# A change to a kernel

A Trainium2 kernel in Tile. Each change is traced through the code before it is run; then its result is given, and at the end why.

## The inputs

From the reference program:

~~~python
D_MODEL = 1024
BATCH = 1
SEQ = 512
DEPTH = 1
DEC_BATCH = 1
DEC_SEQ = 512
PAST_LEN = 128
N_MEM = 256
EPS = 1e-6
S5_WIDTH = D_MODEL // 2
S5_GROUP = 16
S5_GROUPS = S5_WIDTH // S5_GROUP
S5_STATE = 64
DIFF_HEADS = 4
DIFF_DH = D_MODEL // 16
DIFF_VDH = 2 * DIFF_DH
DIFF_QK_WIDTH = 2 * DIFF_HEADS * DIFF_DH
DIFF_WIDTH = DIFF_HEADS * DIFF_VDH
X_HEADS = 4
X_DH = D_MODEL // 8
X_WIDTH = X_HEADS * X_DH
BRANCH_WIDTH = D_MODEL // 2
N_BRANCH = 3
D_FF = -(-8 * D_MODEL // (3 * 256)) * 256
ROPE_THETA = 500000.0
ROPE_DIM = DIFF_DH // 4
Q_BLOCK = 128
IN_SPLITS = (S5_WIDTH,
             S5_WIDTH + DIFF_QK_WIDTH,
             S5_WIDTH + 2 * DIFF_QK_WIDTH,
             S5_WIDTH + 2 * DIFF_QK_WIDTH + DIFF_WIDTH,
             S5_WIDTH + 2 * DIFF_QK_WIDTH + DIFF_WIDTH + X_WIDTH)
IN_COLS = IN_SPLITS[-1] + N_BRANCH * D_MODEL
kernel_name = 'hybrid_s5_diffattn_memory_encoder'
~~~

The reference program's inputs, by name, type and shape:

~~~text
x_prompt: float32 [1, 512, 1024]
x_sample: float32 [1, 512, 1024]
mem_prompt: float32 [1, 256, 1024]
mem_sample: float32 [1, 256, 1024]
norm_mix: float32 [1, 1024]
norm_mem: float32 [1, 1024]
w_in: float32 [1, 1024, 5632]
s5_lambda_re: float32 [1, 2, 32, 64]
s5_lambda_im: float32 [1, 2, 32, 64]
s5_log_step: float32 [1, 2, 32]
s5_b_re: float32 [1, 2, 32, 64, 16]
s5_b_im: float32 [1, 2, 32, 64, 16]
s5_c_re: float32 [1, 2, 32, 16, 64]
s5_c_im: float32 [1, 2, 32, 16, 64]
s5_d: float32 [1, 512]
s5_w_glu: float32 [1, 512, 512]
s5_b_glu: float32 [1, 512]
diff_lambda_q1: float32 [1, 64]
diff_lambda_k1: float32 [1, 64]
diff_lambda_q2: float32 [1, 64]
diff_lambda_k2: float32 [1, 64]
diff_subln: float32 [1, 128]
w_mem_kv: float32 [1, 1024, 1024]
w_up: float32 [1, 3, 512, 1024]
w_out: float32 [1, 1024, 1024]
norm_ffn: float32 [1, 1024]
w_ffn_in: float32 [1, 1024, 5632]
w_ffn_out: float32 [1, 2816, 1024]
norm_final: float32 [1024]
~~~

## The kernel

This version passes the check below. Parts that the changes do not touch are left out, as marked.

~~~python
import math
from contextlib import ExitStack, contextmanager
import numpy as np
import concourse.bass as bass
import concourse.tile as tile
from concourse import mybir
from concourse._compat import with_exitstack
F32 = mybir.dt.float32
F32R = mybir.dt.float32r
I32 = mybir.dt.int32
AF = mybir.ActivationFunctionType
ALU = mybir.AluOpType
AX = mybir.AxisListType
PSUM = bass.MemoryType.PSUM
DRAM = bass.MemoryType.DRAM
P = 128
L = 512
DM = 1024
KD = DM // P
NS = 2
NT = NS * L
EPS = 1e-6
NMEM = 256
FF = 2816
KFF = FF // P
T = 8
NC = L // T
# ... lines 28 to 44 stand in the diff
    wp = ctx.enter_context(tc.tile_pool(name="wp", bufs=2))
    rp = ctx.enter_context(tc.tile_pool(name="rp", bufs=2))
    V.memset(rp.tile([P, 184], F32, name="pad_c", bufs=1), 0.0)
    pools = {}
    def open_tags(es, side=None, **tags):
        for tag, n in tags.items():
            pools[tag] = es.enter_context(tc.tile_pool(name=tag, bufs=n, side=side, reuse_waits="tile"))
    def open_banks(**tags):
        bank_es.close()
        for tag, n in tags.items():
            pools[tag] = bank_es.enter_context(tc.tile_pool(name=tag, bufs=n, space=PSUM, reuse_waits="tile"))
    bank_es = ExitStack()
    open_tags(ctx, ld=4)
    xp_es, phase = ExitStack(), ExitStack()
    open_tags(xp_es, side="right", xp=2 * KD)
    drp = ctx.enter_context(tc.tile_pool(name="drp", bufs=1, space=DRAM))
    def slot(tag, shape=(P, NT), dt=F32, name="sl"):
        return pools[tag].tile(list(shape), dt, tag=tag, name=name)
    def bank(tag="mm"):
        return pools[tag].tile([P, 512], F32, tag=tag, name="bk" + tag)
    def aux():
        return bank("tr")
    ident = cst.tile([P, P], F32, name="ident")
    nc.sync.dma_start(ident, a["ident"])
    vec = cst.tile([P, N_VEC], F32, name="vec")
# ... lines 70 to 72 left out
    V.memset(cst.tile([P, 8], F32, name="pad_l"), 0.0)
    epsc = cst.tile([P, 1], F32, name="epsc")
    S.activation(out=epsc, in_=onec[:, 0:1], func=AF.Copy, scale=EPS)
# ... lines 76 to 78 left out
    def split(hi, lo, src, scale=None):
        if scale is None:
            h = S.copy(hi, src)
            l_ = V.tensor_tensor(out=lo, in0=src, in1=hi.bitcast(F32), op=ALU.subtract)
        else:
            h = S.activation(out=hi, in_=src, func=AF.Copy, scale=scale)
            l_ = V.scalar_tensor_tensor(out=lo, in0=src, scalar=scale, in1=hi.bitcast(F32), op0=ALU.mult, op1=ALU.subtract)
        return h, l_
    last_w = last_s = None
    def weight(src, n=DM, tag=None):
        nonlocal last_w, last_s
        wf = wp.tile([P, DM], F32, tag="wf", name="wf")
        last_w = nc.sync.dma_start(wf[:, :n], src)
        wh, wl = (slot(tag, dt=F32R, name=n_) if tag else wp.tile([P, DM], F32R, tag=n_, name=n_) for n_ in ("wh", "wl"))
        last_s = split(wh[:, :n], wl[:, :n], wf[:, :n])
        return wh, wl
    last_mm = None
    def mm3(outs, wh, wl, xs, k, nk):
        nonlocal last_mm
        ws = slice(k * P, (k + 1) * P)
        for s, (xh, xl) in enumerate(xs):
            PE.matmul(outs[s], wh[:, ws], xh, start=(k == 0), stop=False)
            PE.matmul(outs[s], wh[:, ws], xl, start=False, stop=False)
        for s, (xh, xl) in enumerate(xs):
            last_mm = PE.matmul(outs[s], wl[:, ws], xh, start=False, stop=(k == nk - 1))
    def proj(src, hi, lo, nk=KD, seqs=(0, 1)):
        wh, wl = weight(src, nk * P)
        outs = []
        for s in seqs:
            cs = slice(s * L, (s + 1) * L)
            outs.append(bank())
            for k in range(nk):
                mm3(outs[-1:], wh, wl, [(hi[k][:, cs], lo[k][:, cs])], k, nk)
        return outs
    def sum_sq(acc, x_, first, n=L, eng=PO):
        if first:
            S.square(acc[:, :n], x_)
        else:
            sq = rp.tile([P, L], F32, tag="nsq", name="nsq", bufs=2)
            S.square(sq[:, :n], x_)
            eng.tensor_tensor(out=acc[:, :n], in0=acc[:, :n], in1=sq[:, :n], op=ALU.add)
    def new_acc():
        return rp.tile([P, L], F32, tag="acc", name="acc", bufs=2)
    def rstd(acc, n, nt=4):
        ss = aux()
# ... lines 124 to 132 stand in the diff
            PE.transpose(bc[:, t * P : (t + 1) * P], rs[:, t : t + 1].broadcast_to([P, P]), ident)
        return rs, bc
    open_banks(mm=4, tr=4)
    bD = drp.tile([3, 4, P, NT], F32, name="bD")
    gD = drp.tile([24, P, NT], F32, name="gD")
    mD = drp.tile([4, P, 2, L], F32, name="mD")
    yD = drp.tile([512, T, NS, NC], F32, name="yD")
    uD = drp.tile([512, T, NS, NC], F32, name="uD")
    kx = Ctx()
    kx.__dict__.update(tc=tc, nc=nc, a=a, slot=slot, open_tags=open_tags, aux=aux, drp=drp, ident=ident, vcol=vcol, uD=uD, yD=yD)
    s5 = s5_gen(kx)
    next(s5)
    xh = [slot("xp", dt=F32R, name=f"xh{k}") for k in range(KD)]
    xl = [slot("xp", dt=F32R, name=f"xl{k}") for k in range(KD)]
    mh = [slot("mem", [P, 2, L], F32R, f"mh{i}") for i in range(4)]
    ml = [slot("it" if i else "mem", [P, 2, L], F32R, f"ml{i}") for i in range(4)]
    def mem_part(i):
        mt_ = slot("ld", [P, 2, L], name="mt")
        nc.sync.dma_start(mt_, a["memT"][:, 2 * i : 2 * i + 2, :])
        for j in range(2):
            split(mh[i][:, j, :], ml[i][:, j, :], mt_[:, j, :], scale=vcol("norm_mem", 2 * i + j))
    def sums(src, tag="wb", ss=None, ts=range(4)):
        if ss is None:
            ss = rp.tile([P, 4], F32, tag="ss", name="ss", bufs=3)
        for t in ts:
            tk = slot(tag, [P, DM], name="tk")
            nc.sync.dma_start(tk, src[t])
            S.activation(out=tk, in_=tk, func=AF.Square, accum_out=ss[:, t : t + 1])
        return ss
    xt = [slot("su", [P, KD, L], name="xt0"), [slot("wb", [P, 2, L], name="xt1") for _ in range(4)]]
    xt = [[xt[0][:, k] for k in range(KD)], [xt[1][k // 2][:, k % 2] for k in range(KD)], xt[0], xt[1]]
    def x_load(s, ts=range(4)):
        for i in ts:
            nc.sync.dma_start(xt[2][:, 2 * i : 2 * i + 2] if s == 0 else xt[3][i], a["xT"][s, :, 2 * i : 2 * i + 2, :])
    def x_norm(s, bc, ks):
        cs = slice(s * L, (s + 1) * L)
        for k in ks:
            x_ = xt[s][k]
            V.scalar_tensor_tensor(out=x_, in0=x_, scalar=vcol("norm_mix", k), in1=bc, op0=ALU.mult, op1=ALU.mult)
            S.copy(xh[k][:, cs], x_)
            V.tensor_tensor(out=xl[k][:, cs], in0=x_, in1=xh[k].bitcast(F32)[:, cs], op=ALU.subtract)
    mhk = [mh[i // 2][:, i % 2, :] for i in range(KD)]
    mlk = [ml[i // 2][:, i % 2, :] for i in range(KD)]
    mf = None
    def mem_k(h, w):
        nonlocal mf
        o = aux()
        for i in range(KD):
            mm3([o], *w, [(mhk[i], mlk[i])], i, KD)
        if h % 2 == 0:
            mf = slot("ld", [P, 2, L], name="mf")
        S.copy(mf[:, h % 2], o)
        return mf
    ob = []
    def mem_v(c, w):
        wh, wl = w
        if c == 0:
            ob.extend(bank() for _ in range(4))
        for kk in range(2):
            kt = 2 * c + kk
            wsl = slice(kk * L, kk * L + L)
            for i in range(4):
                tk = slice(i * P, (i + 1) * P)
                PE.matmul(ob[i], mhk[kt][:, tk], wh[:, wsl], start=(kt == 0), stop=False)
                PE.matmul(ob[i], mhk[kt][:, tk], wl[:, wsl], start=False, stop=False)
                PE.matmul(ob[i], mlk[kt][:, tk], wh[:, wsl], start=False, stop=(kt == KD - 1))
    def queued():
        return tc.issue_after(last_w.ins)
    @contextmanager
    def yielding(sp):
        with tc.issue_after(sp[0].ins), tc.issue_after(sp[1].ins):
            yield
    mem_part(0)
    mw = [weight(a["w_mk"][0])]
    for i in range(1, 4):
        mem_part(i)
    mw.append(weight(a["w_mk"][1]))
    with queued():
        next(s5)
        ss0 = sums(a["xN"][0], ts=range(3))
    mem_k(0, mw[0])
    mw.append(weight(a["w_mk"][2]))
    with queued():
        sums(a["xN"][0], ss=ss0, ts=(3,))
        x_load(0, range(2))
    mf0 = mem_k(1, mw[1])
    mw.append(weight(a["w_mk"][3]))
    with queued():
        x_load(0, range(2, 4))
        ss1 = sums(a["xN"][1], ts=range(1))
    _, bc = factor(ss0, DM)
# ... lines 224 to 235 left out
    with yielding(last_s):
        x_norm(0, bc, range(6, 8))
        _, bc = factor(ss1, DM)
        x_norm(1, bc, range(2))
    mem_v(0, mw[4])
    mw.append(weight(a["w_mv"][2]))
    with yielding(last_s):
        x_norm(1, bc, range(2, 6))
    s5_from = last_s
    mem_v(1, mw[5])
    mw.append(weight(a["w_mv"][3]))
# ... lines 247 to 249 left out
    with yielding(last_s):
        x_norm(1, bc, range(6, 8))
    mem_v(2, mw[6])
    mem_v(3, mw[7])
    for s in range(NS):
        mf = slot("ld", [P, 2, L], name="mf")
        for j in range(2):
            S.copy(mf[:, j], ob[2 * s + j])
        nc.sync.dma_start(mD[2 + s], mf)
    uw = [weight(a["w_in"][t]) for t in range(2)]
    with tc.issue_after(s5_from[0].ins):
        next(s5)
    def x_of(k, s):
        return xh[k][:, s * L : (s + 1) * L], xl[k][:, s * L : (s + 1) * L]
    for t2 in range(2):
        if t2:
            uw = [weight(a["w_in"][2 + t]) for t in range(2)]
        us = [slot("ld", [P, T, NS, NC], name="ut") for _ in range(2)]
        for s in range(NS):
            for t in range(2):
                o = bank()
                for k in range(KD):
                    mm3([o], *uw[t], [x_of(k, s)], k, KD)
                S.copy(us[t][:, :, s, :], o.rearrange("p (j c) -> p j c", c=NC))
        for t in range(2):
            nc.sync.dma_start(uD[(2 * t2 + t) * P : (2 * t2 + t + 1) * P], us[t])
    todo = iter(range(24))
    def behind():
        return tc.issue_after(last_mm.ins)
    def gates(n):
        for _ in range(n):
            t = next(todo)
            o = proj(a["w_in"][20 + t], xh, xl)
            gt = slot("ld", name="gt")
            for s in range(NS):
                cs = slice(s * L, (s + 1) * L)
                S.activation(out=gt[:, cs], in_=o[s], func=AF.Tanh, scale=0.5)
            nc.sync.dma_start(gD[t], gt)
    next(s5)
    gates(NG[0])
    next(s5)
    gates(NG[1])
    with behind():
        next(s5)
    next(s5, None)
    open_tags(phase, zt=2, zy=4, zs=8)
# ... lines 296 to 298 left out
    for t in range(4):
        ut, yt = slot("zt", [P, T, NS, NC], name="zu"), slot("zy", [P, T, NS, NC], name="zy")
        nc.sync.dma_start(ut, uD[t * P : (t + 1) * P])
        nc.sync.dma_start(yt, yD[t * P : (t + 1) * P])
        V.scalar_tensor_tensor(out=yt, in0=ut, scalar=vcol("s5_d", t), in1=yt, op0=ALU.mult, op1=ALU.add)
        S.square(ut, yt)
        V.tensor_scalar(out=ut, in0=ut, scalar1=0.044715, scalar2=1.0, op0=ALU.mult, op1=ALU.add)
        V.tensor_tensor(out=ut, in0=ut, in1=yt, op=ALU.mult)
        S.activation(out=ut, in_=ut, func=AF.Tanh, scale=math.sqrt(2.0 / math.pi))
        V.scalar_tensor_tensor(out=yt, in0=ut, scalar=1.0, in1=yt, op0=ALU.add, op1=ALU.mult)
        for s in range(NS):
            split(*(z_[t][:, s * L : (s + 1) * L].rearrange("p (j c) -> p j c", j=T) for z_ in (zh, zl)), yt[:, :, s, :], scale=0.5)
        zs.append(yt)
    gates(NG[2])
    with behind():
        mrs = cst.tile([P, 4], F32, name="mrs")
        mbc = cst.tile([P, L], F32, name="mbc")
        rs_, bc = factor(sums(a["memN"], "ld"), DM)
        V.tensor_copy(mrs, rs_)
        S.copy(mbc, bc)
    bh = rp.tile([P, 4], F32, tag="bh", name="bh")
    V.tensor_scalar_mul(bh, vec[:, VEC["s5_b_glu"][0] : VEC["s5_b_glu"][0] + 4], 0.5)
    for t in range(4):
        o = proj(a["w_glu"][t], zh, zl, 4)
        sg = slot("zt", name="sg")
        for s in range(NS):
            S.activation(out=sg[:, s * L : (s + 1) * L], in_=o[s], func=AF.Tanh, scale=0.5, bias=bh[:, t : t + 1])
        for s in range(NS):
            g_ = sg[:, s * L : (s + 1) * L].rearrange("p (j c) -> p j c", j=T)
# ... lines 328 to 341 stand in the diff
    ves, mes = ExitStack(), ExitStack()
    open_tags(ves, v=4)
    open_tags(phase, mkv=8)
    lp = mes.enter_context(tc.tile_pool(name="lam", bufs=1, reuse_waits="tile"))
    lv = lp.tile([P, 4, 64], F32, tag="lv", name="lv", bufs=1)
    nc.sync.dma_start(lv, a["lamv"])
    V.tensor_tensor(out=lv[:, 0:2, :], in0=lv[:, 0:2, :], in1=lv[:, 2:4, :], op=ALU.mult)
    ld = lp.tile([P, 2], F32, tag="ld", name="ld", bufs=1)
    V.tensor_reduce(out=ld, in_=lv[:, 0:2, :], axis=AX.X, op=ALU.add)
    le = exp_small(nc, lp, ld, 2)
    nlam = cst.tile([P, 1], F32, name="nlam")
    V.tensor_scalar(out=nlam, in0=le[:, 1:2], scalar1=1.0, scalar2=-LAMBDA_INIT, op0=ALU.mult, op1=ALU.add)
    V.tensor_tensor(out=nlam, in0=nlam, in1=le[:, 0:1], op=ALU.subtract)
    g04 = cst.tile([P, 1], F32, name="g04")
    V.tensor_scalar_mul(g04, vcol("diff_subln"), 0.5 * (1.0 - LAMBDA_INIT))
    mkh, mkl, mvh, mvl = [], [], [], []
    for i in range(4):
        th, tl = slot("mkv", [P, 2, L], F32R, "mkvh"), slot("mkv", [P, 2, L], F32R, "mkvl")
        mt_ = slot("ld", [P, 2, L], name="mt")
        nc.sync.dma_start(mt_, mD[i])
        if i < 2:
            V.tensor_tensor(out=mt_, in0=mt_, in1=mbc.unsqueeze(1).broadcast_to([P, 2, L]), op=ALU.mult)
            split(th, tl, mt_)
        else:
            for j in range(2):
                split(th[:, j], tl[:, j], mt_[:, j], scale=mrs[:, 2 * i - 4 + j : 2 * i - 3 + j])
        if i < 2:
            mkh += [th[:, 0], th[:, 1]]
            mkl += [tl[:, 0], tl[:, 1]]
        else:
            mvh.append(th)
            mvl.append(tl)
    mes.close()
    open_banks(mm=2, sc=3, tr=2, oo=1)
    open_tags(phase, xT=4)
    xa = phase.enter_context(tc.tile_pool(name="xa", bufs=2, reuse_waits="tile"))
    xcol = phase.enter_context(tc.tile_pool(name="xcol", bufs=2, reuse_waits="tile"))
    res_ = ExitStack()
    rpp = res_.enter_context(tc.tile_pool(name="rope", bufs=1, side="right", reuse_waits="tile"))
    rope = []
    for nm in ("c", "s"):
# ... lines 383 to 433 stand in the diff
                PE.matmul(oo, mvh[s][:, j, hs], pTh[:, j, :], start=(j == 0), stop=False)
                PE.matmul(oo, mvh[s][:, j, hs], pTl[:, j, :], start=False, stop=False)
                PE.matmul(oo, mvl[s][:, j, hs], pTh[:, j, :], start=False, stop=(j == 1))
# ... lines 437 to 459 stand in the diff
                if is_q:
                    S.activation(out=m_[own, cs], in_=t1[own], func=AF.Copy, scale=0.125)
                    V.scalar_tensor_tensor(out=m_[other, cs], in0=t1[own], scalar=0.125, in1=m_[own, cs].bitcast(F32),
                                           op0=ALU.mult, op1=ALU.subtract)
                else:
                    S.copy(m_[own, cs], t1[own])
# ... lines 466 to 513 stand in the diff
        bh_ = [slot(tags[t], [P, NT], F32R, f"yh{t}") for t in range(4)]
        bl_ = [slot(tags[t], [P, NT], F32R, f"yl{t}") for t in range(4)]
        for t in range(4):
            yt = slot("ld", name="yt")
# ... lines 518 to 575 stand in the diff
    open_tags(tes, side="right", th0=2, tl0=2)
    ses = ExitStack()
    open_tags(ses, side="right", x1=4, xr=2, ts=1)
    x1D = drp.tile([KD, P, NT], F32, name="x1D")
    x1 = {}
    accs = [new_acc() for _ in range(NS)]
    def out_tile(m, s, w):
        cs = slice(s * L, (s + 1) * L)
        xr = slot("xr", [P, L], name="xr")
        nc.sync.dma_start(xr, a["xT"][s, :, m, :])
        ps = bank()
        for k in range(KD):
            mm3([ps], w[0], w[1], [(mgh[k][:, cs], mgl[k][:, cs])], k, KD)
        V.tensor_tensor(out=x1[m][:, cs], in0=ps, in1=xr, op=ALU.add)
        nc.sync.dma_start(x1D[m, :, cs], x1[m][:, cs])
        sum_sq(accs[s], x1[m][:, cs], m == 0)
    def operands(i):
        xa_, xb_ = x1[i], x1[i + 4]
        S.activation(out=xa_, in_=xa_, func=AF.Copy, scale=vcol("norm_ffn", i))
        V.tensor_scalar_mul(xb_, xb_, vcol("norm_ffn", i + 4))
        b11, b12, b21, b22 = xa_[:, 0:L], xa_[:, L:NT], xb_[:, 0:L], xb_[:, L:NT]
        t_ = slot("ts", [P, 4, L], name="ts")
        V.tensor_tensor(out=t_[:, 0], in0=b12, in1=b11, op=ALU.subtract)
        PO.tensor_tensor(out=t_[:, 2], in0=b22, in1=b12, op=ALU.subtract)
        V.tensor_tensor(out=t_[:, 1], in0=b22, in1=t_[:, 0], op=ALU.subtract)
        V.tensor_tensor(out=t_[:, 3], in0=b21, in1=t_[:, 1], op=ALU.subtract)
        j = i // 2
        th, tl = slot(f"th{j}", [P, 7, L], F32R, "th"), slot(f"tl{j}", [P, 7, L], F32R, "tl")
        split(th[:, 0], tl[:, 0], b11)
        split(th[:, 1:3].rearrange("p a n -> p (a n)"), tl[:, 1:3].rearrange("p a n -> p (a n)"), xb_)
        split(th[:, 3:5], tl[:, 3:5], t_[:, 0:2])
        split(th[:, 5:7], tl[:, 5:7], t_[:, 2:4])
        return th, tl
    H = 4 * P
    def weights4(i):
        a1, a2 = (wp.tile([P, DM], F32, tag="wf", name="wf") for _ in range(2))
        nc.sync.dma_start(a1, a["w_fg"][i])
        nc.sync.dma_start(a2, a["w_fu"][i])
        res = {}
        def sp(pool, src, sfx, *names):
            n = len(names) * H
            wh, wl = (pool.tile([P, DM], F32R, tag=t_ + sfx, name=t_, bufs=2) for t_ in ("wh", "wl"))
            split(wh[:, :n], wl[:, :n], src)
            for j, nm in enumerate(names):
                res[nm] = (wh[:, j * H : (j + 1) * H], wl[:, j * H : (j + 1) * H])
        sp(wp, a1, "", "A11", "A12")
        sp(wp, a2[:, H:], "", "A22")
        yield res
        s12, s34 = (slot("ws", name="ws") for _ in range(2))
        PO.tensor_tensor(out=s12[:, :H], in0=a2[:, :H], in1=a2[:, H:], op=ALU.add)
        PO.tensor_tensor(out=s12[:, H:], in0=s12[:, :H], in1=a1[:, :H], op=ALU.subtract)
        PO.tensor_tensor(out=s34[:, H:], in0=a1[:, H:], in1=s12[:, H:], op=ALU.subtract)
        PO.tensor_tensor(out=s34[:, :H], in0=a1[:, :H], in1=a2[:, :H], op=ALU.subtract)
        yield
        sp(ap2, s12, "s", "S1", "S2")
        sp(ap2, s34, "s", "S3", "S4")
        yield
    ops = []
    for i in range(3):
        for m in (i, i + 4):
            x1[m] = slot("x1", name=f"x1_{m}")
            w = weight(a["w_out"][m])
            for s in range(NS):
                out_tile(m, s, w)
        if i < 2:
            ops.append(operands(i))
    x1[3], x1[7] = slot("x1", name="x1_3"), slot("x1", name="x1_7")
    ws = [weight(a["w_out"][m]) for m in (3, 7)]
    for s in range(NS):
        for m, w in zip((3, 7), ws):
            out_tile(m, s, w)
    phase.close()
    open_tags(phase, th1=2, tl1=2, ws=2)
    w0 = weights4(0)
    res0 = next(w0)
    next(w0)
    ops.append(operands(2))
    ops.append(operands(3))
    ses.close()
    ap2 = phase.enter_context(tc.tile_pool(name="ffn", bufs=1, reuse_waits="tile"))
    next(w0)
    aD = [drp.tile([P, NT], F32, name=f"aD{i}") for i in range(KFF)]
    def product(ps, w, o, ks=range(4)):
        wh, wl = w
        for k in ks:
            th, tl = ops[k]
            ws_ = slice(k * P, (k + 1) * P)
            PE.matmul(ps, wh[:, ws_], th[:, o], start=(k == 0), stop=False)
            PE.matmul(ps, wh[:, ws_], tl[:, o], start=False, stop=False)
            PE.matmul(ps, wl[:, ws_], th[:, o], start=False, stop=(k == 3))
    SEVEN = (("A11", 0), ("S2", 4), ("A12", 1), ("S3", 5), ("S1", 3), ("A22", 6), ("S4", 2))
    def products(i, w):
        if i == 0:
            ps = [bank() for _ in range(6)]
# ... lines 670 to 674 left out
            last = bank()
            product(last, w["S4"], 2)
            yield last
        elif i == KFF - 1:
            ps = [bank() for _ in range(6)] + [aux()]
# ... lines 680 to 683 left out
        else:
            for nm, o in SEVEN:
                p_ = bank()
                product(p_, w[nm], o)
                yield p_
    for i in range(KFF):
# ... lines 690 to 695 left out
        def summed(tag, p_, other, bufs=1):
# ... lines 697 to 699 left out
        ps = products(i, w)
        p0 = next(ps)
        if i == 0:
            for s in range(NS):
                _, bc = rstd(accs[s], DM)
# ... lines 705 to 716 left out
        for s, gf, up in ((0, gf0, up0), (1, gf1, up1)):
            cs = slice(s * L, (s + 1) * L)
# ... lines 719 to 726 left out
    open_tags(phase, yo=4)
    aes = ExitStack()
    open_tags(aes, side="right", aa=14, ab=14)
    y, y2 = [], []
    def final(acc, c0, n):
        cs = slice(c0, c0 + n)
        _, bc = rstd(acc, DM, n // P)
# ... lines 734 to 739 left out
    for bi, nb in enumerate(FBLK):
# ... lines 741 to 748 left out
        last, kept = bi == len(FBLK) - 1, {}
        for parts in (((0, L),), ((L, L // 2),), ((L + L // 2, L // 2),)) if last else (((0, L), (L, L)),):
            acc = new_acc() if last else None
            for m in range(KD):
# ... lines 753 to 761 left out
                if not last:
                    wh, wl = weight(wsrc, nb * P)
                elif m in kept:
                    wh, wl = kept[m]
# ... lines 766 to 790 left out
def exp_small(nc, pool, x, n):
    V = nc.vector
# ... lines 793 to 795 left out
    V.tensor_scalar(out=xc, in0=x, scalar1=-87.0, scalar2=88.0, op0=ALU.max, op1=ALU.min)
    V.tensor_scalar(out=t, in0=xc, scalar1=1.4426950408889634, scalar2=ROUND + 127.0, op0=ALU.mult, op1=ALU.add)
    V.tensor_scalar(out=k, in0=t, scalar1=-(ROUND + 127.0), scalar2=None, op0=ALU.add)
    V.scalar_tensor_tensor(out=f, in0=k, scalar=-0.693359375, in1=xc, op0=ALU.mult, op1=ALU.add)
    V.scalar_tensor_tensor(out=f, in0=k, scalar=2.12194440e-4, in1=f, op0=ALU.mult, op1=ALU.add)
    cs = [1.0 / math.factorial(i) for i in range(1, 9)]
    V.tensor_scalar_mul(p, f, cs[7])
    for i in range(6, -1, -1):
        V.scalar_tensor_tensor(out=p, in0=p, scalar=cs[i], in1=f, op0=ALU.add, op1=ALU.mult)
    V.tensor_scalar(out=k.bitcast(I32), in0=t.bitcast(I32), scalar1=23, scalar2=None, op0=ALU.logical_shift_left)
    V.scalar_tensor_tensor(out=p, in0=p, scalar=1.0, in1=k, op0=ALU.add, op1=ALU.mult)
    V.tensor_scalar(out=t, in0=x, scalar1=-87.34, scalar2=None, op0=ALU.is_ge)
    V.tensor_tensor(out=p, in0=p, in1=t, op=ALU.mult)
    return p
def s5_gen(k):
    tc, nc, a, slot, aux, drp, ident = k.tc, k.nc, k.a, k.slot, k.aux, k.drp, k.ident
    V, S, PO, PE = nc.vector, nc.scalar, nc.gpsimd, nc.tensor
    st, pre, rt = ExitStack(), ExitStack(), ExitStack()
    k.open_tags(st, su=1)
    sp = st.enter_context(tc.tile_pool(name="s5", bufs=1, reuse_waits="tile"))
    cp = rt.enter_context(tc.tile_pool(name="s5c", bufs=1, side="right", reuse_waits="tile"))
    V.memset(cp.tile([P, 64], F32, name="pad_s"), 0.0)
    k.open_tags(rt, side="right", it=3, wb=6)
    k.open_tags(pre, mem=5)
    pp = pre.enter_context(tc.tile_pool(name="s5p", bufs=1, reuse_waits="tile"))
# ... lines 821 to 832 left out
    def sm(nm, n=G):
# ... lines 834 to 836 left out
    V.tensor_tensor(out=ea, in0=lr, in1=step, op=ALU.mult)
    V.tensor_tensor(out=th, in0=li, in1=step, op=ALU.mult)
    V.tensor_scalar(out=ea, in0=ea, scalar1=-87.0, scalar2=1.0 / 128.0, op0=ALU.max, op1=ALU.mult)
# ... lines 840 to 842 left out
        V.scalar_tensor_tensor(out=E, in0=E, scalar=1.0 / math.factorial(i), in1=ea, op0=ALU.add, op1=ALU.mult)
    for i in range(7):
        V.scalar_tensor_tensor(out=E, in0=E, scalar=2.0, in1=E, op0=ALU.add, op1=ALU.mult)
    n_, hh = sm("n_"), sm("hh")
    V.tensor_scalar(out=n_, in0=th, scalar1=1.0 / (2.0 * math.pi), scalar2=ROUND, op0=ALU.mult, op1=ALU.add)
    V.tensor_scalar(out=n_, in0=n_, scalar1=-ROUND, scalar2=None, op0=ALU.add)
# ... lines 849 to 851 left out
    V.scalar_tensor_tensor(out=hh, in0=n_, scalar=-c1, in1=th, op0=ALU.mult, op1=ALU.add)
    V.scalar_tensor_tensor(out=hh, in0=n_, scalar=-c2, in1=hh, op0=ALU.mult, op1=ALU.add)
    V.scalar_tensor_tensor(out=hh, in0=n_, scalar=-c3, in1=hh, op0=ALU.mult, op1=ALU.add)
    V.tensor_scalar_mul(hh, hh, 0.5)
    h2, sh, ch = sm("h2"), sm("sh"), sm("ch")
    V.tensor_tensor(out=h2, in0=hh, in1=hh, op=ALU.mult)
    sc = [(-1.0) ** i / math.factorial(2 * i + 1) for i in range(8)]
# ... lines 859 to 862 left out
        V.scalar_tensor_tensor(out=sh, in0=sh, scalar=sc[i], in1=h2, op0=ALU.add, op1=ALU.mult)
        V.scalar_tensor_tensor(out=ch, in0=ch, scalar=cc[i], in1=h2, op0=ALU.add, op1=ALU.mult)
    V.scalar_tensor_tensor(out=sh, in0=sh, scalar=1.0, in1=hh, op0=ALU.add, op1=ALU.mult)
    V.tensor_scalar(out=ch, in0=ch, scalar1=1.0, scalar2=None, op0=ALU.add)
    sn, cm = sm("sn"), sm("cm")
    V.scalar_tensor_tensor(out=sn, in0=sh, scalar=2.0, in1=ch, op0=ALU.mult, op1=ALU.mult)
    V.scalar_tensor_tensor(out=cm, in0=sh, scalar=-2.0, in1=sh, op0=ALU.mult, op1=ALU.mult)
# ... lines 870 to 874 left out
    V.tensor_scalar(out=cp1, in0=cm, scalar1=1.0, scalar2=None, op0=ALU.add)
    V.scalar_tensor_tensor(out=pr[:, 1, :], in0=E, scalar=1.0, in1=cp1, op0=ALU.add, op1=ALU.mult)
    V.scalar_tensor_tensor(out=pi[:, 1, :], in0=E, scalar=1.0, in1=sn, op0=ALU.add, op1=ALU.mult)
    def cmul(eng, outr, outi, ar, ai, br, bi, t1, t2):
        eng.tensor_tensor(out=t1, in0=ar, in1=br, op=ALU.mult)
        eng.tensor_tensor(out=t2, in0=ai, in1=bi, op=ALU.mult)
        eng.tensor_tensor(out=outr, in0=t1, in1=t2, op=ALU.subtract)
        eng.tensor_tensor(out=t1, in0=ar, in1=bi, op=ALU.mult)
        eng.tensor_tensor(out=t2, in0=ai, in1=br, op=ALU.mult)
        eng.tensor_tensor(out=outi, in0=t1, in1=t2, op=ALU.add)
# ... lines 885 to 893 left out
    V.tensor_tensor(out=mr, in0=E, in1=cp1, op=ALU.mult)
    V.tensor_tensor(out=mr, in0=mr, in1=cm, op=ALU.add)
    V.tensor_tensor(out=dn, in0=lr, in1=lr, op=ALU.mult)
    V.tensor_tensor(out=gi, in0=li, in1=li, op=ALU.mult)
    V.tensor_tensor(out=dn, in0=dn, in1=gi, op=ALU.add)
    V.reciprocal(dn, dn)
    cmul(V, gi, gr, pi[:, 1, :], mr, lr, li, ta[:, :G], tb[:, :G])
    V.tensor_tensor(out=gr, in0=gr, in1=dn, op=ALU.mult)
    V.tensor_tensor(out=gi, in0=gi, in1=dn, op=ALU.mult)
# ... lines 903 to 909 left out
    for (q_, x_, s_) in ((qr, xr_, pr), (qi, xi_, pi)):
# ... lines 911 to 926 left out
    def cprod(tag, ar, ai, xr, xi, sub):
        tiles = [slot(tag, [P, 8, 8 if sub else 9, 16], name=n_) for n_ in ("cxr", "cxi")]
        for o_, x1, x2, op in ((tiles[0], ar, ai, ALU.subtract if sub else ALU.add), (tiles[1], ai, ar, ALU.add if sub else ALU.subtract)):
            o_ = o_[:, :, 0:8, :]
            t1 = slot(tag, sh4, name="ct1")
# ... lines 932 to 935 left out
    def input_weights(o):
        res = []
        for w_ in cprod("it", by_group(b_r, o), by_group(b_i, o), by_token(qr, o), by_token(qi, o), True):
            w_ = w_.rearrange("p g e h -> p (g e h)")
            t_ = slot("wb", [P, 8 * P], name="wb")
            for g4 in range(2):
                tr = aux()
# ... lines 943 to 949 left out
    gD = drp.tile([G, 16, 15, 16], F32, name="gD5")
# ... lines 951 to 988 left out
    ss = st.enter_context(tc.tile_pool(name="s5s", bufs=1, reuse_waits="tile"))
    st_t = ss.tile([P, 2, G, NS, NC], F32, name="st")
    PO.memset(st_t[:, :, :, :, 0:1], 0.0)
    for o in range(4):
        for ri, w_ in enumerate(wbs[o]):
            for g4 in range(2):
                ps = aux()
# ... lines 996 to 1009 left out
    for i in range(2, NC):
        p_ = sp.tile([P, 2, G * NS], F32, tag="p_", name="p_")
        q_ = sp.tile([P, 2, G * NS], F32, tag="q_", name="q_")
        V.tensor_tensor(out=p_, in0=sv[:, :, :, i - 1], in1=l8rv, op=ALU.mult)
        V.tensor_tensor(out=q_, in0=sv[:, ::-1, :, i - 1], in1=l8iv, op=ALU.mult)
        V.tensor_tensor(out=p_, in0=p_, in1=sv[:, :, :, i], op=ALU.add)
        V.tensor_tensor(out=sv[:, :, :, i], in0=p_, in1=q_, op=ALU.add)
    yield
    rt.close()
    k.open_tags(rt, side="right", x2=2, ow=6, sy=2)
    yv = k.yD.rearrange("(g h) j s c -> j h g (s c)", h=16)
    for o in range(4):
# ... lines 1022 to 1034 left out
        for g4 in range(2):
            ps = aux()
# ... lines 1037 to 1078 left out
    a["w_in"] = _mtiles(w)
# ... lines 1080 to 1084 left out
    a["w_up"] = np.stack([_mtiles(i["w_up"][0, n]) for n in range(3)])
# ... lines 1086 to 1101 left out
    for nm in ("re", "im"):
# ... lines 1103 to 1121 left out
~~~

## The check

Each version is built for the chip and then run in the instruction-level simulator with its race detector on. The run must end, and the outputs must be finite and agree with the reference within bounds. A version can fail by a data race, a semaphore race, a deadlock, NaN or inf, wrong values, a read of memory that it has not written, or a refusal by the build. The simulator fills memory that was never written with NaN and refuses most reads of bytes that still belong to an earlier tile. Tile gives a tile its slot at its first write; tiles of one tag take their slots in the order in which the code first writes them, while other ready work may be reordered; a deadlock over slots is found when the kernel is built.

## Change 1, to the kernel above

~~~diff
--- before.py
+++ after.py
@@ -28,17 +28,24 @@
 G = 32
 FBLK = (3, 5, 7, 7)
 NG = (7, 5, 7)
-NG_X = ((0, 0), (0, 0), (0, 0), (1, 0))
-NG_D = ((0, 0, 1, 1), (0, 0, 0, 0), (0, 0, 1, 1))
-NM = (0, 3, 4)
-VPOS = (6, 8)
 ROUND = 12582912.0
 class Ctx:
     pass
+class InOrder:
+    def __init__(self, tc, eng):
+        self.tc, self.eng, self.on = tc, eng, False
+    def put(self, ins):
+        if self.on:
+            self.tc.keep_in_program_order(ins)
+        return ins
+    def matmul(self, *args, **kw):
+        return self.put(self.eng.matmul(*args, **kw))
+    def transpose(self, *args, **kw):
+        return self.put(self.eng.transpose(*args, **kw))
 @with_exitstack
 def encoder(ctx: ExitStack, tc: tile.TileContext, a, out):
     nc = tc.nc
-    V, S, PO, PE = nc.vector, nc.scalar, nc.gpsimd, nc.tensor
+    V, S, PO, PE = nc.vector, nc.scalar, nc.gpsimd, InOrder(tc, nc.tensor)
     cst = ctx.enter_context(tc.tile_pool(name="cst", bufs=1))
     edge = ctx.enter_context(tc.tile_pool(name="edge", bufs=1, side="right"))
     V.memset(edge.tile([P, 248], F32, name="pad_r"), 0.0)
@@ -124,9 +131,9 @@
         for t in range(nt):
             PE.matmul(ss[:, t : t + 1], acc[:, t * P : (t + 1) * P], onec[:, 0:1], start=(t == 0), stop=(t == nt - 1))
         return factor(ss, n, nt)
-    def factor(ss, n, nt=4):
+    def factor(ss, n, nt=4, bias=epsc):
         rs = rp.tile([P, 4], F32, tag="rs", name="rs", bufs=4)
-        S.activation(out=rs[:, :nt], in_=ss[:, :nt], func=AF.Sqrt, scale=1.0 / n, bias=epsc)
+        S.activation(out=rs[:, :nt], in_=ss[:, :nt], func=AF.Sqrt, scale=1.0 / n, bias=bias)
         V.reciprocal(rs[:, :nt], rs[:, :nt])
         bc = aux()
         for t in range(nt):
@@ -328,14 +335,16 @@
             V.scalar_tensor_tensor(out=g_, in0=g_, scalar=1.0, in1=zs[t][:, :, s, :], op0=ALU.add, op1=ALU.mult)
         nc.sync.dma_start(bD[0, t], sg)
     phase.close()
-    def softmax_parts(pool, col, sc, n, scale, nm):
+    def softmax_parts(pool, col, sc, n, scale, nm, sums=None, bufs=2):
         nb = col.tile([P, 1], F32, tag=nm + "nb", name="nb")
         V.tensor_reduce(out=nb, in_=sc, axis=AX.X, op=ALU.max, negate=True)
         if scale != 1.0:
             V.tensor_scalar_mul(nb, nb, scale)
-        e = pool.tile([P, n], F32, tag=nm + "e", name="e")
-        sm = col.tile([P, 1], F32, tag=nm + "s", name="sm")
+        e = pool.tile([P, n], F32, tag=nm + "e", name="e", bufs=bufs)
+        sm = col.tile([P, 1], F32, tag=nm + "s", name="sm") if sums is None else sums
         S.activation(out=e, in_=sc, func=AF.Exp, bias=nb, scale=scale, accum_out=sm)
+        if sums is not None:
+            return e, sm
         r = col.tile([P, 1], F32, tag=nm + "r", name="r")
         V.reciprocal(r, sm)
         return e, r
@@ -383,51 +392,103 @@
         r_ = rpp.tile([P, L], F32, tag=f"r{nm}", name=f"r{nm}")
         nc.sync.dma_start(r_, a["rope_" + nm])
         rope.append(r_)
-    def v_half(hf):
+    queue = []
+    owed = 0
+    def fill(n):
+        nonlocal owed
+        owed += n
+        while owed > 0 and queue:
+            r = next(queue[0], None)
+            if r is None:
+                queue.pop(0)
+            else:
+                owed -= r
+        if not queue:
+            owed = 0
+    def finish(g):
+        while any(g is g_ for g_ in queue):
+            fill(1)
+    def units(src, hi, lo, use, nk=KD):
+        wh, wl = weight(src, nk * P)
+        for s in range(NS):
+            cs = slice(s * L, (s + 1) * L)
+            o = bank()
+            for k in range(nk):
+                mm3([o], wh, wl, [(hi[k][:, cs], lo[k][:, cs])], k, nk)
+                if k == nk - 1:
+                    use(s, o)
+                if k % 2 == 1:
+                    yield 6
+    def gate_units():
+        t = next(todo)
+        gt = slot("ld", name="gt")
+        def use(s, o):
+            S.activation(out=gt[:, s * L : (s + 1) * L], in_=o, func=AF.Tanh, scale=0.5)
+        yield from units(a["w_in"][20 + t], xh, xl, use)
+        nc.sync.dma_start(gD[t], gt)
+    def v_units(hf, res):
         ws = [weight(a["w_v"][hf, c]) for c in range(2)]
-        res = []
         for s in range(NS):
-            ob = [bank(), bank()]
-            for kt in range(KD):
-                wh, wl = ws[kt // 4]
-                wsl = slice(kt % 4 * 256, kt % 4 * 256 + 256)
-                for i in range(4):
-                    dst = ob[i // 2][:, (i % 2) * 256 : (i % 2) * 256 + 256]
-                    tk = slice(s * L + i * P, s * L + (i + 1) * P)
-                    PE.matmul(dst, xh[kt][:, tk], wh[:, wsl], start=(kt == 0 and i % 2 == 0), stop=False)
-                    PE.matmul(dst, xh[kt][:, tk], wl[:, wsl], start=False, stop=False)
-                    PE.matmul(dst, xl[kt][:, tk], wh[:, wsl], start=False, stop=(kt == KD - 1 and i % 2 == 1))
             vh, vl = (slot("v2" if hf == 1 and s == 0 else "v", [P, 4, 256], F32R, n_) for n_ in ("vh", "vl"))
-            for t in range(4):
-                split(vh[:, t, :], vl[:, t, :], ob[t // 2][:, (t % 2) * 256 : (t % 2) * 256 + 256])
+            for i2 in range(2):
+                ob = bank()
+                for kt in range(KD):
+                    wh, wl = ws[kt // 4]
+                    wsl = slice(kt % 4 * 256, kt % 4 * 256 + 256)
+                    for i in range(2):
+                        dst = ob[:, i * 256 : i * 256 + 256]
+                        tk = slice(s * L + (2 * i2 + i) * P, s * L + (2 * i2 + i + 1) * P)
+                        PE.matmul(dst, xh[kt][:, tk], wh[:, wsl], start=(kt == 0 and i == 0), stop=False)
+                        PE.matmul(dst, xh[kt][:, tk], wl[:, wsl], start=False, stop=False)
+                        PE.matmul(dst, xl[kt][:, tk], wh[:, wsl], start=False, stop=(kt == KD - 1 and i == 1))
+                    if kt == KD - 1:
+                        split(*(v_[:, 2 * i2 : 2 * i2 + 2, :].rearrange("p t n -> p (t n)") for v_ in (vh, vl)), ob)
+                    if kt % 2 == 1:
+                        yield 6
             res.append((vh, vl))
-        return res
-    for h in range(4):
-        o = proj(a["w_in"][16 + h], xh, xl)
-        qs = []
-        for s in range(NS):
-            qh, ql = (xa.tile([P, L], F32R, tag=n_, name=n_, bufs=3) for n_ in ("qh", "ql"))
-            split(qh, ql, o[s])
-            qs.append((qh, ql))
-        for s in range(NS):
-            if 2 * h + s == VPOS[0]:
-                vv = v_half(0)
+    qs = {}
+    def xq_units(h):
+        def use(s, o):
+            qs[h, s] = tuple(xa.tile([P, L], F32R, tag=n_, name=n_, bufs=3) for n_ in ("qh", "ql"))
+            split(*qs[h, s], o)
+        return units(a["w_in"][16 + h], xh, xl, use)
+    v0, v1, dq0 = [], [], {}
+    for _ in xq_units(0):
+        pass
+    xq = {h: xq_units(h) for h in range(1, 4)}
+    queue += [xq[1], gate_units(), xq[2], xq[3], v_units(0, v0), units(a["w_in"][4], xh, xl, dq0.__setitem__)]
+    PE.on = True
+    steps = [(h, s, lt) for h in range(4) for s in range(NS) for lt in range(4)]
+    es, pT = {}, {}
+    AHEAD = 2
+    for i in range(-AHEAD, len(steps) + 1):
+        if i + AHEAD < len(steps):
+            h, s, lt = steps[i + AHEAD]
+            if h and s == lt == 0:
+                finish(xq[h])
             ms = slice(s * NMEM, (s + 1) * NMEM)
-            pTh = slot("xT", [P, 2, L], F32R, "xpTh")
-            pTl = slot("xT", [P, 2, L], F32R, "xpTl")
-            for lt in range(4):
-                qh, ql = (q_[:, lt * P : (lt + 1) * P] for q_ in qs[s])
-                sc = bank("sc")
-                PE.matmul(sc[:, :NMEM], qh, mkh[h][:, ms], start=True, stop=False)
-                PE.matmul(sc[:, :NMEM], qh, mkl[h][:, ms], start=False, stop=False)
-                PE.matmul(sc[:, :NMEM], ql, mkh[h][:, ms], start=False, stop=True)
-                e, r = softmax_parts(xa, xcol, sc[:, :NMEM], NMEM, P ** -0.5, "x")
-                V.tensor_scalar_mul(e, e, r)
-                tr = aux()
-                for j in range(2):
-                    PE.transpose(tr[:, j * P : (j + 1) * P], e[:, j * P : (j + 1) * P], ident)
-                split(pTh[:, :, lt * P : (lt + 1) * P], pTl[:, :, lt * P : (lt + 1) * P],
-                      tr[:, : 2 * P].rearrange("p (j q) -> p j q", j=2))
+            qh, ql = (q_[:, lt * P : (lt + 1) * P] for q_ in qs[h, s])
+            sc = bank("sc")
+            PE.matmul(sc[:, :NMEM], qh, mkh[h][:, ms], start=True, stop=False)
+            PE.matmul(sc[:, :NMEM], qh, mkl[h][:, ms], start=False, stop=False)
+            PE.matmul(sc[:, :NMEM], ql, mkh[h][:, ms], start=False, stop=True)
+            e, r = softmax_parts(xa, xcol, sc[:, :NMEM], NMEM, P ** -0.5, "x", bufs=3)
+            V.tensor_scalar_mul(e, e, r)
+            es[i + AHEAD] = e
+        fill(5)
+        if 0 <= i < len(steps):
+            h, s, lt = steps[i]
+            if lt == 0:
+                pT[h, s] = tuple(slot("xT", [P, 2, L], F32R, n_) for n_ in ("xpTh", "xpTl"))
+            e = es.pop(i)
+            tr = aux()
+            for j in range(2):
+                PE.transpose(tr[:, j * P : (j + 1) * P], e[:, j * P : (j + 1) * P], ident)
+            split(*(p_[:, :, lt * P : (lt + 1) * P] for p_ in pT[h, s]), tr[:, : 2 * P].rearrange("p (j q) -> p j q", j=2))
+        fill(5)
+        if i > 0 and steps[i - 1][2] == 3:
+            h, s, _ = steps[i - 1]
+            pTh, pTl = pT.pop((h, s))
             oo = bank("oo")
             hs = slice(h * P, (h + 1) * P)
             for j in range(2):
@@ -437,23 +498,23 @@
             osb = xa.tile([P, L], F32, tag="osb", name="xosb", bufs=1)
             S.copy(osb, oo)
             nc.sync.dma_start(bD[2, h, :, s * L : (s + 1) * L], osb)
-            gates(NG_X[h][s])
+    while queue:
+        fill(6)
     phase.close()
-    open_tags(phase, v2=2, qk=8, pT=4)
+    open_tags(phase, v2=2, qk=12, pT=4)
     ap_ = phase.enter_context(tc.tile_pool(name="att", bufs=2, reuse_waits="tile"))
     acol = phase.enter_context(tc.tile_pool(name="acol", bufs=2, reuse_waits="tile"))
     mask = [(i + 8) if i < 8 else (i - 8 if i < 16 else i) for i in range(32)]
     LO, HI = slice(0, 64), slice(64, P)
-    def qk_tile(mt, is_q):
-        o = proj(a["w_in"][mt], xh, xl)
+    def rotated(is_q):
         m0, m1 = (slot("qk", [P, NT], F32R, n_) for n_ in ("m0", "m1"))
         kl = (None, None) if is_q else tuple(slot("qk", [P, NT], F32R, n_) for n_ in ("l0", "l1"))
-        for s in range(NS):
+        def use(s, o):
             cs = slice(s * L, (s + 1) * L)
             t1 = ap_.tile([P, L], F32, tag="t1", name="t1", bufs=1)
-            V.tensor_tensor(out=t1, in0=o[s], in1=rope[0], op=ALU.mult)
+            V.tensor_tensor(out=t1, in0=o, in1=rope[0], op=ALU.mult)
             t2 = ap_.tile([P, L], F32, tag="t2", name="t2", bufs=1)
-            V.stream_shuffle(t2, o[s], mask)
+            V.stream_shuffle(t2, o, mask)
             PO.tensor_tensor(out=t2, in0=t2, in1=rope[1], op=ALU.mult)
             PO.tensor_tensor(out=t1, in0=t1, in1=t2, op=ALU.add)
             for m_, l_, own, other in ((m0, kl[0], LO, HI), (m1, kl[1], HI, LO)):
@@ -466,48 +527,11 @@
                     nc.sync.dma_start(m_[other, cs].bitcast(F32), m_[own, cs].bitcast(F32))
                     V.tensor_tensor(out=l_[own, cs], in0=t1[own], in1=m_[own, cs].bitcast(F32), op=ALU.subtract)
                     nc.sync.dma_start(l_[other, cs].bitcast(F32), l_[own, cs].bitcast(F32))
-        return (m0, m1) if is_q else (m0, m1, *kl)
-    def attend(h, s, q, kk, v):
-        cs = slice(s * L, (s + 1) * L)
-        oo = bank("oo")
-        vs = slice((h % 2) * P, (h % 2) * P + P)
-        vh, vl = v
-        for qh in range(2):
-            pH = slot("pT", [P, 4, 2 * P], F32R, "pH")
-            pL = slot("pT", [P, 4, 2 * P], F32R, "pL")
-            for q2 in range(2):
-                q0 = s * L + (2 * qh + q2) * P
-                er = []
-                for mp in range(2):
-                    sc = bank("sc")
-                    PE.matmul(sc, q[mp][:, q0 : q0 + P], kk[mp][:, cs], start=True, stop=False)
-                    PE.matmul(sc, q[mp][:, q0 : q0 + P], kk[2 + mp][:, cs], start=False, stop=True)
-                    er.append(softmax_parts(ap_, acol, sc, L, 1.0, f"d{mp}"))
-                (e0, r0), (e1, r1) = er
-                V.tensor_tensor(out=r1, in0=r1, in1=nlam, op=ALU.mult)
-                V.tensor_scalar_mul(e0, e0, r0)
-                V.scalar_tensor_tensor(out=e0, in0=e1, scalar=r1, in1=e0, op0=ALU.mult, op1=ALU.add)
-                tr = aux()
-                for j in range(4):
-                    PE.transpose(tr[:, j * P : (j + 1) * P], e0[:, j * P : (j + 1) * P], ident)
-                split(pH[:, :, q2 * P : (q2 + 1) * P], pL[:, :, q2 * P : (q2 + 1) * P], tr.rearrange("p (j q) -> p j q", j=4))
-            od = oo[:, qh * 2 * P : (qh + 1) * 2 * P]
-            for j in range(4):
-                PE.matmul(od, vh[:, j, vs], pH[:, j, :], start=(j == 0), stop=False)
-                PE.matmul(od, vh[:, j, vs], pL[:, j, :], start=False, stop=False)
-                PE.matmul(od, vl[:, j, vs], pH[:, j, :], start=False, stop=(j == 3))
-        osb = rp.tile([P, L], F32, tag="nsq", name="osb", bufs=2)
-        S.copy(osb, oo)
-        tr = aux()
-        ss = rp.tile([P, 4], F32, tag="ss", name="ss", bufs=3)
-        for t in range(4):
-            PE.transpose(tr[:, t * P : (t + 1) * P], osb[:, t * P : (t + 1) * P], ident)
-        sq = new_acc()
-        for t in range(4):
-            S.activation(out=sq[:, t * P : (t + 1) * P], in_=tr[:, t * P : (t + 1) * P], func=AF.Square, accum_out=ss[:, t : t + 1])
-        _, bc = factor(ss, P)
-        V.scalar_tensor_tensor(out=osb, in0=osb, scalar=g04, in1=bc, op0=ALU.mult, op1=ALU.mult)
-        nc.sync.dma_start(bD[1, h, :, cs], osb)
+        return ((m0, m1) if is_q else (m0, m1, *kl)), use
+    qk = {}
+    def qk_units(h, is_q):
+        qk[h, is_q], use = rotated(is_q)
+        yield from units(a["w_in"][(4 if is_q else 8) + h], xh, xl, use)
     mg = [None] * KD
     mgh, mgl = [None] * KD, [None] * KD
     def merge_in(n, tags="yyyy"):
@@ -518,58 +542,141 @@
             nc.sync.dma_start(yt, bD[n, t])
             split(bh_[t], bl_[t], yt, scale=(0.125, None, 0.5)[n])
         return bh_, bl_
-    def merge(n, b, ms, first=False, last=False):
-        for m in ms:
-            gt = slot("ld", name="gl")
-            nc.sync.dma_start(gt, gD[n * KD + m])
-            o = proj(a["w_up"][n, m], *b, 4)
-            if first:
-                mg[m] = slot("mg", name=f"mg{m}")
-            for s in range(NS):
-                cs = slice(s * L, (s + 1) * L)
-                dst = mg[m] if first else gt
-                V.scalar_tensor_tensor(out=dst[:, cs], in0=gt[:, cs], scalar=1.0, in1=o[s], op0=ALU.add, op1=ALU.mult)
-            if not first:
-                PO.tensor_tensor(out=mg[m], in0=mg[m], in1=gt, op=ALU.add)
-            if last:
-                mgh[m] = slot("ms", [P, NT], F32R, f"mgh{m}")
-                mgl[m] = slot("ms", [P, NT], F32R, f"mgl{m}")
-                split(mgh[m], mgl[m], mg[m])
+    def merge_units(n, b, m, first=False, last=False):
+        gt = slot("ld", name="gl")
+        nc.sync.dma_start(gt, gD[n * KD + m])
+        if first:
+            mg[m] = slot("mg", name=f"mg{m}")
+        def use(s, o):
+            cs = slice(s * L, (s + 1) * L)
+            dst = mg[m] if first else gt
+            V.scalar_tensor_tensor(out=dst[:, cs], in0=gt[:, cs], scalar=1.0, in1=o, op0=ALU.add, op1=ALU.mult)
+        yield from units(a["w_up"][n, m], *b, use, 4)
+        if not first:
+            PO.tensor_tensor(out=mg[m], in0=mg[m], in1=gt, op=ALU.add)
+        if last:
+            mgh[m] = slot("ms", [P, NT], F32R, f"mgh{m}")
+            mgl[m] = slot("ms", [P, NT], F32R, f"mgl{m}")
+            split(mgh[m], mgl[m], mg[m])
     mes = ExitStack()
-    v1 = None
-    for h in range(4):
-        if h == 2:
-            vv = v1 or v_half(1)
-        q = qk_tile(4 + h, True)
-        if h < 3:
-            gates(NG_D[h][0])
-        kk = qk_tile(8 + h, False)
-        if h == 3:
-            res_.close()
-            xp_es.close()
-            open_tags(mes, side="right", mg=8, y=8)
-            b0 = merge_in(0)
-        for s in range(NS):
-            if 2 * h + s == VPOS[1]:
-                v1 = v_half(1)
-            if h == 3:
-                merge(0, b0, range(NM[s], NM[s + 1]), first=True)
-            else:
-                gates(NG_D[h][1 + s])
-            attend(h, s, q, kk, vv[s])
-        if h < 3:
-            gates(NG_D[h][3])
-        else:
-            merge(0, b0, range(NM[2], KD), first=True)
-    b2 = merge_in(2)
-    merge(2, b2, range(KD))
+    b0 = []
+    def first_in():
+        b0.append(merge_in(0, ["qk", "qk", "qk", "v"]))
+        yield 0
+    def merges():
+        res_.close()
+        xp_es.close()
+        open_tags(mes, side="right", mg=8, y=8)
+        for m in range(KD):
+            if m == 4:
+                b2 = merge_in(2)
+            yield from merge_units(0, b0[0], m, first=True)
+        for m in range(KD):
+            yield from merge_units(2, b2, m)
+    qk[0, True], use = rotated(True)
+    for s in range(NS):
+        use(s, dq0[s])
+    for _ in qk_units(0, False):
+        pass
+    for _ in gate_units():
+        pass
+    dk = {h: qk_units(h, False) for h in range(1, 4)}
+    v1_ = v_units(1, v1)
+    queue += [qk_units(1, True), dk[1], gate_units(), qk_units(2, True), dk[2], v1_, qk_units(3, True), dk[3], gate_units(),
+              gate_units(), merges()]
+    s0, ss, osb = {}, {}, {}
+    def score(i):
+        h, s, qt = steps[i]
+        cs = slice(s * L, (s + 1) * L)
+        if h and s == qt == 0:
+            finish(dk[h])
+        if qt == 0:
+            s0[h, s] = acol.tile([P, 4], F32, tag="s0", name="s0", bufs=3)
+        q, kk, er = qk[h, True], qk[h, False], []
+        q0 = s * L + qt * P
+        for mp in range(2):
+            sc = bank("sc")
+            PE.matmul(sc, q[mp][:, q0 : q0 + P], kk[mp][:, cs], start=True, stop=False)
+            PE.matmul(sc, q[mp][:, q0 : q0 + P], kk[2 + mp][:, cs], start=False, stop=True)
+            er.append(softmax_parts(ap_, acol, sc, L, 1.0, f"d{mp}", None if mp else s0[h, s][:, qt : qt + 1]))
+        (e0, sm0), (e1, r1) = er
+        V.scalar_tensor_tensor(out=r1, in0=r1, scalar=nlam, in1=sm0, op0=ALU.mult, op1=ALU.mult)
+        V.scalar_tensor_tensor(out=e0, in0=e1, scalar=r1, in1=e0, op0=ALU.mult, op1=ALU.add)
+        es[i] = e0
+    def turn(i):
+        h, s, qt = steps[i]
+        if qt % 2 == 0:
+            pT[h, s, qt // 2] = tuple(slot("pT", [P, 4, 2 * P], F32R, n_) for n_ in ("pH", "pL"))
+        e0 = es.pop(i)
+        tr = aux()
+        for j in range(4):
+            PE.transpose(tr[:, j * P : (j + 1) * P], e0[:, j * P : (j + 1) * P], ident)
+        ps = slice(qt % 2 * P, qt % 2 * P + P)
+        split(*(p_[:, :, ps] for p_ in pT[h, s, qt // 2]), tr.rearrange("p (j q) -> p j q", j=4))
+    def outputs(i):
+        h, s, qt = steps[i]
+        if h == 2 and s == qt - 1 == 0:
+            finish(v1_)
+        vh, vl = (v1 if h >= 2 else v0)[s]
+        vs = slice((h % 2) * P, (h % 2) * P + P)
+        pH, pL = pT.pop((h, s, qt // 2))
+        if qt == 1:
+            osb[h, s] = bank("oo")
+        od = osb[h, s][:, qt // 2 * 2 * P : (qt // 2 + 1) * 2 * P]
+        for j in range(4):
+            PE.matmul(od, vh[:, j, vs], pH[:, j, :], start=(j == 0), stop=False)
+            PE.matmul(od, vh[:, j, vs], pL[:, j, :], start=False, stop=False)
+            PE.matmul(od, vl[:, j, vs], pH[:, j, :], start=False, stop=(j == 3))
+        if qt == 3:
+            o_ = rp.tile([P, L], F32, tag="nsq", name="osb", bufs=2)
+            S.copy(o_, osb[h, s])
+            osb[h, s] = o_
+    def squares(i):
+        h, s, _ = steps[i]
+        tr = aux()
+        ss[h, s] = rp.tile([P, 4], F32, tag="ss", name="ss", bufs=3)
+        for t in range(4):
+            PE.transpose(tr[:, t * P : (t + 1) * P], osb[h, s][:, t * P : (t + 1) * P], ident)
+        sq = new_acc()
+        for t in range(4):
+            S.activation(out=sq[:, t * P : (t + 1) * P], in_=tr[:, t * P : (t + 1) * P], func=AF.Square,
+                         accum_out=ss[h, s][:, t : t + 1])
+        V.scalar_tensor_tensor(out=s0[h, s], in0=s0[h, s], scalar=EPS * P, in1=s0[h, s], op0=ALU.mult, op1=ALU.mult)
+        V.tensor_tensor(out=ss[h, s], in0=ss[h, s], in1=s0[h, s], op=ALU.add)
+    def normed(i):
+        h, s, _ = steps[i]
+        _, bc = factor(ss[h, s], P, bias=0.0)
+        V.scalar_tensor_tensor(out=osb[h, s], in0=osb[h, s], scalar=g04, in1=bc, op0=ALU.mult, op1=ALU.mult)
+        nc.sync.dma_start(bD[1, h, :, s * L : (s + 1) * L], osb[h, s])
+    n = len(steps)
+    for i in range(-1, n + 3):
+        if i + 1 < n:
+            score(i + 1)
+        if i == 22:
+            queue.insert(1, first_in())
+        if i > 2 and steps[i - 3][2] == 3:
+            normed(i - 3)
+        fill(10)
+        if 0 <= i < n:
+            turn(i)
+        if 0 < i <= n and steps[i - 1][2] % 2:
+            outputs(i - 1)
+        fill(10)
+        if 1 < i <= n + 1 and steps[i - 2][2] == 3:
+            squares(i - 2)
+    while queue:
+        fill(6)
+    PE.on = False
     phase.close()
     ves.close()
     open_banks(mm=6, tr=2)
     open_tags(phase, ms=16)
     ves = ExitStack()
     open_tags(ves, z=6)
-    merge(1, merge_in(1, "zzzy"), range(KD), last=True)
+    b1 = merge_in(1, "zzzy")
+    for m in range(KD):
+        for _ in merge_units(1, b1, m, last=True):
+            pass
     mes.close()
     ves.close()
     tes = ExitStack()
~~~

### Trace

1. Hunks in order.
- Constants: `NG_X`, `NG_D`, `NM`, `VPOS` go. `InOrder` wraps `nc.tensor`.
- `factor` gains `bias=epsc`.
- `softmax_parts` gains `sums` and `bufs`, touching tags `xe`, `d0e`, `d1e` and `s0`.
- Cross attention: `queue`, `fill` and generators replace `v_half`, `qk_tile`, `attend` and `merge`. Touched are banks `mm`=2, `sc`=3, `tr`=2, `oo`=1 and tags `qh`/`ql` (3), `xT` (4), `v` (4), `ld` (4).
- Differential attention: `qk` goes from 8 to 12, with `pT`=4 and `v2`=2. `first_in` puts branch 0 operands in `qk` and `v` slots.
- Last merge: `merge_units` is drained for n=1.

2. Wrapper and names. `put` returns the instruction, so `last_mm.ins` still works. `s5_gen` takes `nc.tensor` itself. `epsc` is made before `factor` is defined. Gates: NG gives 7+5+7=19, cross attention adds 1, and differential attention adds one direct and three queued. That is 24, equal to `iter(range(24))`, so every `gD` row is written.

3. Cross queue size. One `units` with nk=8 yields 2·4·6=48, and `v_units` yields 96. The queue is 48+48+48+48+96+48=336. The loop runs i=-2..32, 35 trips of 10, so 350. `finish(xq[1])` falls at i=6, after 80 requested against 48 needed. `xq[2]` needs 144 at i=14 (160), and `xq[3]` needs 192 at i=22 (240). All are in `qs` before their score.

4. Can the three `qh` slots lock? Number the tiles t0..t7 by (h,s). t3 needs t0 free: its split comes between 42 and 48, at i=2, and score(3) was at i=1. t5 (144) needs t2, whose last score is at i=9, in time. t7 is written as the count passes from 186 to 192. The request reaches 190 at the end of i=16, so that split is written then, but t4's last reader is score(19) at i=17. The writer precedes the reader of the old tile in program order.

5. Followed through: TensorE is held in order, and t7's matmuls precede score(19). What does score(19) need? It needs t4's data, long written, and an `sc` bank. Three banks hold 16, 17 and 18, and bank 16 is freed by reduce and exp of step 16, written earlier. Between them stands only the `oo` group of step 15, whose `pT` was split at i=15. None waits for t7's split, so t4 is released and the split proceeds. The next `mm` bank, for `v_units`, is requested after score(19). No cycle.

6. Other cross slots. `xe`=3 holds e(i), e(i+1) and e(i+2). `xT`=4 holds two pairs, and the old pair is read at the same trip that starts the new one. `dq0` keeps both `mm` banks past `phase.close()`. It is last in the queue, nothing asks for `mm` before `use(s, dq0[s])`, and that reads them first.

7. V banks. `ob` carries two 256-column groups with `start=(kt == 0 and i == 0)`. The Trainium skill's PSUM page says `first_mm` clears bits over the bank and a later matmul without it overwrites where the bit is clear. The i=1 group therefore starts by overwriting disjoint columns. `res.append` runs on the resume after the last yield. For v0 the queue must resume to reach `dq0`, and for v1 `finish(v1_)` runs until the generator is popped.

8. Differential queue. Entries end at 48, 96, 144, 192, 240, 336, 384, 432, 480, 528, then merges of 16·24=384. Each trip asks for 20. `finish(dk[1])` at i=7 has 160 against 96, `dk[2]` at i=15 has 320 against 240, and `dk[3]` at i=23 has 480 against 432. Before the fill of i=22 the request is 460, so `queue[0]` is the gate after `dk[3]`. `queue.insert(1, first_in())` lands ahead of the last gate and `merges()`, so `b0[0]` exists. Its `yield 0` is not None and does no harm.

9. `qk` slots: six per head, twelve for two heads. Head 2's first write is near 168 (i≥6), after score(7). Head 3's is near 360, and head 1 ended with score(15) at i=14. `first_in` needs six: head 3 holds six, head 2's are free after score(23) at i=22, and `first_in` runs at i=23.

10. `v` slots. v1's s=1 tiles are first written near 312 (i=14). v0[0] was last read by outputs(11) at i=12. `first_in` takes two more, v0[1]'s, last read by outputs(15) at i=16. [P,4,256] and [P,NT] are both 4 KiB. `merges` closes `rope` and `xp` after the last gate and `dk[3]`, so their readers are written earlier. `merge_in(2)` takes eight fresh `y` slots.

11. Other lifetimes. `d0e`=2 holds e0(i) and e0(i+1). `pT` holds two pairs. `oo` is taken at qt=1 and copied at qt=3 before the next. `s0`=3 has at most two live, `osb` lives three trips in two `nsq` buffers, and `ss` lives one trip. The second half's start in `oo` clears bits only, and the first group has ended.

12. Arithmetic. The old sum is e0/s0 + nlam·e1/s1, and the new one is that times s0. `ss` gets `EPS * P * s0²`, and scale 1/P gives mean + EPS·s0², so the root carries the factor s0 and cancels it. `s0[:, qt]` has queries on partitions, as `ss[:, t]` after the transpose. `bias=0.0` is an immediate, a form that the Trainium skill's ScalarE page allows. The root's argument is positive, since s0≥1. The VectorE operands start at partition 0.

13. Space is the open count. In KiB: `xp` 64, rope 4, `v` 16, `v2` 8, `qk` 48, `pT` 16, `att` 4+8, `ld` 16, `wp` 24, `acc`+`nsq` 8. That is 216, and pads, constants and columns bring about 6, so near 222. The Trainium skill's SBUF page gives 224 active and about 208 after the descriptor scratch. By that figure the build would refuse.

14. Which limit applies? The passing code late in the s5 phase keeps `xp` 64, `su` 16, `st_t` 2·32·2·64·4 bytes = 32, ten slots in `x2`, `ow`, `sy` (about 40 if each is 4 KiB), and about 52 fixed: 204 before the `s5` pool. That probably exceeds 208, which points at a larger limit, but the tile sizes are in lines left out. All printed DMAs go through `nc.sync`. The point stays open rather than closed.

15. Weighing. Slot orders, bank orders, queue arithmetic and the rescaled norm close. The riskiest new access is t7's split ahead of t4's last reader, closed by score(19) depending only on earlier work. What remains is the total near 222 KiB, a refusal if the scratch is reserved. The forecast is a pass, with a space refusal as the main alternative.

Verdict before the run: it passes the check (chance of passing: 70 in 100).

### Result

The version passed the check.

## Why change 1 passed

A near version deadlocked:

~~~text
DeadlockException: Deadlock detected!
Tile vh_5592 (needed by I-5685, InstTensorCopy from kernel.py::88) is waiting for a slot of tag 'v' of pool 'v' (bufs=4); all of that tag's slots are held by vh_4328, vh_4534, vl_4329, vl_4535.
Tile bkmm_5795 (needed by I-5796, InstMatmult from kernel.py::42) is waiting for a slot of tag 'mm' of pool 'mm' (bufs=2); all of that tag's slots are held by bkmm_5594, bkmm_5687.
Tile wf_6506 (needed by I-6507, InstDMACopy from kernel.py::98) is waiting for a slot of tag 'wf' (without tag= or offset=, a tile's tag is its name) of pool 'wp' (bufs=2); all of that tag's slots are held by wf_6133, wf_6311.
[cut]
~~~

From that version to this one:

~~~diff
--- before.py
+++ after.py
@@ -561,4 +561,7 @@
     mes = ExitStack()
     b0 = []
+    def first_in():
+        b0.append(merge_in(0, ["qk", "qk", "qk", "v"]))
+        yield 0
     def merges():
         res_.close()
@@ -580,5 +583,6 @@
     dk = {h: qk_units(h, False) for h in range(1, 4)}
     v1_ = v_units(1, v1)
-    queue += [qk_units(1, True), dk[1], v1_, qk_units(2, True), dk[2], qk_units(3, True), dk[3], gate_units(), gate_units(), merges()]
+    queue += [qk_units(1, True), dk[1], gate_units(), qk_units(2, True), dk[2], v1_, qk_units(3, True), dk[3], gate_units(),
+              gate_units(), merges()]
     s0, ss, osb = {}, {}, {}
     def score(i):
@@ -603,5 +607,5 @@
         h, s, qt = steps[i]
         if qt % 2 == 0:
-            pT[h, s] = tuple(slot("pT", [P, 4, 2 * P], F32R, n_) for n_ in ("pH", "pL"))
+            pT[h, s, qt // 2] = tuple(slot("pT", [P, 4, 2 * P], F32R, n_) for n_ in ("pH", "pL"))
         e0 = es.pop(i)
         tr = aux()
@@ -609,5 +613,5 @@
             PE.transpose(tr[:, j * P : (j + 1) * P], e0[:, j * P : (j + 1) * P], ident)
         ps = slice(qt % 2 * P, qt % 2 * P + P)
-        split(*(p_[:, :, ps] for p_ in pT[h, s]), tr.rearrange("p (j q) -> p j q", j=4))
+        split(*(p_[:, :, ps] for p_ in pT[h, s, qt // 2]), tr.rearrange("p (j q) -> p j q", j=4))
     def outputs(i):
         h, s, qt = steps[i]
@@ -616,5 +620,5 @@
         vh, vl = (v1 if h >= 2 else v0)[s]
         vs = slice((h % 2) * P, (h % 2) * P + P)
-        pH, pL = pT[h, s]
+        pH, pL = pT.pop((h, s, qt // 2))
         if qt == 1:
             osb[h, s] = bank("oo")
@@ -650,5 +654,5 @@
             score(i + 1)
         if i == 22:
-            b0.append(merge_in(0, ["qk", "qk", "qk", "v"]))
+            queue.insert(1, first_in())
         if i > 2 and steps[i - 3][2] == 3:
             normed(i - 3)
~~~

The place most easily broken is the reuse of the four `v` slots by the second half's `s` = 1 tiles.

In the near version `v1_` stood third, covering 96 to 192. Its `s` = 1 split falls between 162 and 168, reached by the first `fill(10)` of i=7. It needs the slots of `v0[0]`, still to be read by `outputs(9)` and `outputs(11)` at i=10 and i=12. The split waits and keeps its bank (likely `bkmm_5594`), the next bank fills, and the bank after it is wanted at i=8. With `PE.on = True` its matmul cannot be passed by those later readers. That is the message: `vh_5592` waits for `v`, `bkmm_5795` for `mm`.

Now `dk[2], v1_, qk_units(3, True)` puts `v1_` at 240 to 336. The split falls between 306 and 312, at i=14, after `outputs(11)`. The rule is from code and message: under held TensorE order, a tile's first write must not block matmuls that precede the old tile's last reader.

The near version also keyed `pT[h, s]`, which `turn` at qt=2 replaced before `outputs` of qt=1 read it. `pT[h, s, qt // 2]` prevents that.

On a chip. No chip run of this version is shown, and a pass in the simulator leaves that open.

The trace in hindsight. The forecast was right, and step 10 decided it: "near 312 (i=14)" against `outputs(11)` "at i=12". Both recount correctly.

Step 7 is false in "for v1 `finish(v1_)` runs until the generator is popped". `outputs(17)` calls it at i=18, when 390 has been requested against 336. Plain `fill` popped the generator at i=15, at 340, so the call does nothing.

Step 11 counted the `pT` pairs but did not test which pair `outputs` picks up after `turn`.

Steps 13 and 14 rested partly on left-out tile sizes. The pass settles that this build accepts the layout. The printed part does sum to 216 KiB, above the skill page's roughly 208.

To carry over. When work is queued as filler between matmuls kept in program order, compute for each reused slot the trip of the new tile's first write and of the old tile's last reader. If the write comes first, check that it blocks no matmul that precedes that reader, by the new tile itself or by a bank it holds.
